# A change to a kernel

A Trainium2 kernel in raw Bass. Each change is traced through the code before it is run; then its result is given, and at the end why.

## The inputs

From the reference program:

~~~python
D_MODEL = 1024
BATCH = 1
SEQ = 1024
DEPTH = 2
CHUNK = 64
QBLOCK = 128
PLE_DIM = 256
EPS = 1e-6
NEG_INF = -1e30
MLA_HEADS = 8
MLA_NOPE = 64
MLA_ROPE = 32
MLA_V = 64
MLA_Q_LORA = 384
MLA_KV_LORA = 256
ROPE_THETA = 10000.0
CHK_HEADS = 8
CHK_DIM = 64
LEFT_CHUNKS = 8
REL_CLIP = 256
FOX_HEADS = 16
FOX_DIM = 64
MLA_WIDTH = MLA_HEADS * MLA_V
CHK_WIDTH = CHK_HEADS * CHK_DIM
FOX_WIDTH = FOX_HEADS * FOX_DIM
AB_SIZES = (MLA_Q_LORA, MLA_KV_LORA, MLA_ROPE, MLA_WIDTH, CHK_WIDTH, CHK_WIDTH, CHK_WIDTH, CHK_WIDTH)
AB_IN = sum(AB_SIZES)
FOX_SIZES = (FOX_WIDTH, FOX_WIDTH, FOX_WIDTH, FOX_WIDTH, FOX_HEADS)
FOX_IN = sum(FOX_SIZES)
N_AB = (DEPTH + 1) // 2
N_FOX = DEPTH // 2
kernel_name = 'hybrid_mla_chunkrel_fox_trunk'
_drawn_inputs = setup_inputs
def setup_inputs(seed: int = 0) -> dict:
    key = jax.random.key(seed)
    ks = jax.random.split(key, 24)
    def nrm(k, shape, scale):
        return jax.random.normal(k, shape, jnp.float32) * scale
    def gain(k, shape):
        return 1.0 + nrm(k, shape, 0.05)
    offsets = jax.random.randint(ks[2], (BATCH, 1), 0, 4096, dtype=jnp.int32)
    positions = offsets + jnp.arange(SEQ, dtype=jnp.int32)[None, :]
    return {
        'x': nrm(ks[0], (BATCH, SEQ, D_MODEL), 1.0),
        'p': nrm(ks[1], (DEPTH, BATCH, SEQ, PLE_DIM), 1.0),
        'positions': positions,
        'norm_g': gain(ks[3], (DEPTH, D_MODEL)),
        'ab_w_in': nrm(ks[4], (N_AB, D_MODEL, AB_IN), D_MODEL ** -0.5),
        'mla_q_norm': gain(ks[5], (N_AB, MLA_Q_LORA)),
        'mla_w_uq': nrm(ks[6], (N_AB, MLA_Q_LORA, MLA_HEADS * (MLA_NOPE + MLA_ROPE)), MLA_Q_LORA ** -0.5),
        'mla_kv_norm': gain(ks[7], (N_AB, MLA_KV_LORA)),
        'mla_w_ukv': nrm(ks[8], (N_AB, MLA_KV_LORA, MLA_HEADS * (MLA_NOPE + MLA_V)), MLA_KV_LORA ** -0.5),
        'mla_q_gain': gain(ks[9], (N_AB, MLA_NOPE + MLA_ROPE)),
        'mla_k_gain': gain(ks[10], (N_AB, MLA_NOPE + MLA_ROPE)),
        'chk_q_gain': gain(ks[11], (N_AB, CHK_DIM)),
        'chk_k_gain': gain(ks[12], (N_AB, CHK_DIM)),
        'chk_rel_bias': nrm(ks[13], (N_AB, CHK_HEADS, 2 * REL_CLIP + 1), 0.1),
        'ab_w_out': nrm(ks[14], (N_AB, MLA_WIDTH + CHK_WIDTH, D_MODEL), (MLA_WIDTH + CHK_WIDTH) ** -0.5),
        'fox_w_in': nrm(ks[15], (N_FOX, D_MODEL, FOX_IN), D_MODEL ** -0.5),
        'fox_b_f': 2.0 + nrm(ks[16], (N_FOX, FOX_HEADS), 0.1),
        'fox_q_gain': gain(ks[17], (N_FOX, FOX_DIM)),
        'fox_k_gain': gain(ks[18], (N_FOX, FOX_DIM)),
        'fox_w_out': nrm(ks[19], (N_FOX, FOX_WIDTH, D_MODEL), FOX_WIDTH ** -0.5),
        'pe_w': nrm(ks[20], (DEPTH, PLE_DIM, D_MODEL), PLE_DIM ** -0.5),
        'pe_gate_norm': gain(ks[21], (DEPTH, D_MODEL)),
        'pe_gate_w': nrm(ks[22], (DEPTH, D_MODEL, D_MODEL), D_MODEL ** -0.5),
    }
def setup_inputs(seed=0):
    import zlib
    import numpy as np
    out = dict(_drawn_inputs(seed))
    spreads = {}
    factors = {'norm_g': 3.229,
     'mla_q_norm': 8.0,
     'mla_kv_norm': 8.0,
     'mla_q_gain': 8.0,
     'mla_k_gain': 8.0,
     'chk_q_gain': 8.0,
     'chk_k_gain': 8.0,
     'chk_rel_bias': 8.0,
     'fox_b_f': 16.186,
     'fox_q_gain': 7.658,
     'fox_k_gain': 7.649,
     'pe_gate_norm': 23.195}
    for name, (base, spread) in spreads.items():
        noise = np.random.default_rng([zlib.crc32(name.encode()), seed]).standard_normal(out[name].shape)
        drawn = base * np.exp(spread * noise) if base else spread * noise
        out[name] = __import__('jax').numpy.asarray(drawn.astype(out[name].dtype))
    for name, factor in factors.items():
        out[name] = (out[name] * factor).astype(out[name].dtype)
    return out
~~~

## The kernel

This version passes the check below. Parts that the changes do not touch are left out, as marked.

~~~python
from contextlib import ExitStack
import numpy as np
import concourse.bass as bass
from concourse import mybir
F32 = mybir.dt.float32
F32R = mybir.dt.float32r
BF16 = mybir.dt.bfloat16
I32 = mybir.dt.int32
ALU = mybir.AluOpType
ACT = mybir.ActivationFunctionType
AX_X = mybir.AxisListType.X
AX_XY = mybir.AxisListType.XY
P = 128
D = 1024
S = 1024
KD = D // P
ST = S // P
HALF = 512
# ... lines 19 to 23 left out
HEADS = 8
NOPE, ROPE, VDIM = 64, 32, 64
QK = NOPE + ROPE
MROWS = QK + 8
QLORA, KVLORA = 384, 256
# ... lines 29 to 33 left out
CLIP = 256
FH = 16
# ... lines 36 to 42 left out
def wait(eng, sem, value):
    if isinstance(value, int) and value <= 0:
        return
    eng.wait_ge(sem, value)
def build(nc, x, p, positions, norm_g, ab_w_in, mla_q_norm, mla_w_uq, mla_kv_norm, mla_w_ukv,
# ... lines 48 to 51 left out
    def dram(name, shape):
        return nc.dram_tensor(name, shape, F32, kind="Internal").ap()
# ... lines 54 to 56 left out
    s_v = dram("s_v", [FH, P, ST, P])
    s_g = dram("s_g", [FH, 64, S])
    s_mq = dram("s_mq", [2, HEADS, QK, S])
    s_mk = dram("s_mk", [2, HEADS, QK, S])
    f_q = dram("f_q", [2, FH, 64, S])
    f_k = dram("f_k", [2, FH, 64, S])
    f_v = dram("f_v", [FH, P, ST, P])
    f_g = dram("f_g", [FH, 64, S])
    s_cum = dram("s_cum", [FH, 3, S])
    s_rel = dram("s_rel", [HEADS, 768])
# ... lines 67 to 72 stand in the diff
            self.stack, self.tag, self.numbers = stack, tag, []
        def sb(self, name, shape, dt=F32):
            return self.stack.enter_context(nc.sbuf_tensor(f"{self.tag}_{name}", shape, dt))
        def ps(self, name, shape, dt=F32):
            return self.stack.enter_context(nc.psum_tensor(f"{self.tag}_{name}", shape, dt))
        def sem(self, name):
            handle = self.stack.enter_context(nc.semaphore(f"{self.tag}_{name}"))
            self.numbers.append(handle.num)
            return handle
# ... lines 82 to 87 left out
    G = Space(top, "g")
    a_hi = G.sb("a_hi", [P, KD, S], F32R)
    a_lo = G.sb("a_lo", [P, KD, S], F32R)
    ident = G.sb("ident", [P, P])
    ident_b = G.sb("ident_b", [P, P], BF16)
    causal = G.sb("causal", [P, P], BF16)
    gcol = G.sb("gcol", [P, 6])
    b_f = G.sb("b_f", [FH, 1])
    one = G.sb("one", [P, ST])
    CHK_Q, CHK_K, FOX_Q, FOX_K, MLA_Q, MLA_K = range(6)
# ... lines 98 to 103 stand in the diff
        q, k, qx, kx = (qk_area[:, b, n, :] for n in range(4))
        if kind == "mla":
            pairs = [(q[0:QK], qs[0]), (k[0:QK], ks[0]), (qx[0:QK], qs[1]), (kx[0:QK], ks[1])]
# ... lines 107 to 111 left out
        if kind == "fox":
# ... lines 113 to 117 left out
    tail_stored = G.sem("tail_stored")
    TAIL = 2
    def first_parts(n):
        part = slice(n * HALF, (n + 1) * HALF)
        return w_raw[:, part], area[:, part], area[:, W_CAP:2 * W_CAP][:, part]
    class Weights:
        def __init__(self, sp, cap, table, early=0, ready=0):
# ... lines 125 to 189 left out
    bias_wrote = G.sem("bias_wrote")
    skewed, rows_stored = G.sem("skewed"), G.sem("rows_stored")
    def stage_ab():
        with ExitStack() as st:
# ... lines 194 to 241 left out
            rows_made = sp.sem("rows_made")
            x_sq, x_inv, x_root, x_made = sp.sem("x_sq"), sp.sem("x_inv"), sp.sem("x_root"), sp.sem("x_made")
            summed = sp.sem("summed")
            squared, inverted, rooted, scaled = (sp.sem(n) for n in ("squared", "inverted", "rooted", "scaled"))
# ... lines 246 to 271 left out
            NU = len(units)
# ... lines 273 to 353 left out
            with nc.Block() as block:
# ... lines 355 to 462 left out
                    def evacuate(u):
                        kind, c, t = units[u]
                        src = acc[:, banks[u][0]:banks[u][-1] + 1, :]
                        act.wait_ge(summed, u + 1)
                        if ("e", u) in outs_at:
                            o = outs_at["e", u]
                            slot_free(o)
                            if kind == "v":
                                nc.scalar.activation(small_of_v(staged[:, o % 4, 0:HALF], False).bitcast(F32R),
                                                     src[:, 0, 0:256].rearrange("q (c b n) -> q c b n", c=2, b=2),
                                                     ACT.Copy).then_inc(out_made, 1)
                                return
                            if kind == "g":
                                nc.scalar.activation(staged[:, o % 4, 0:HALF], src[:, 0, :], ACT.Silu).then_inc(out_made, 1)
                                return
                            heads = src.rearrange("q b (h n) -> q b h n", n=P)
                            nc.scalar.activation(small_of_v(staged[:, o % 4, :], False).bitcast(F32R), v_of(u), ACT.Copy)\
                                .then_inc(out_made, 1)
                            nc.scalar.activation(sq[:, 0:HALF].rearrange("q (b h n) -> q b h n", b=2, h=4),
                                                 heads[:, :, :, 0:NOPE], ACT.Square).then_inc(squared, 1)
                        e = norm_at[u]
                        if kind == "lq":
                            nc.scalar.activation(sq[:, 0:QLORA], src[:, 0, 0:QLORA], ACT.Square,
                                                 accum_out=ss[:, e % 4, 0:1]).then_inc(squared, 1)
                        elif kind == "lk":
                            nc.scalar.activation(kr[:, t, :], src[:, 0, KVLORA:KVLORA + ROPE], ACT.Copy)
                            nc.scalar.activation(sq[:, HALF:HALF + ROPE], src[:, 0, KVLORA:KVLORA + ROPE], ACT.Square,
                                                 accum_out=kr_ss[:, 0, t:t + 1])
                            nc.scalar.activation(sq[:, 0:KVLORA], src[:, 0, 0:KVLORA], ACT.Square,
                                                 accum_out=ss[:, e % 4, 0:1]).then_inc(squared, 1)
                        elif kind == "qk":
                            nc.scalar.activation(sq[:, 0:HALF], src[:, 0, :], ACT.Square).then_inc(squared, 1)
                        elif kind == "mq":
                            nc.scalar.activation(sq[:, 0:768].rearrange("q (b n) -> q b n", b=2), src[:, :, 0:384],
                                                 ACT.Square).then_inc(squared, 1)
                        w = 1 if kind in ("lq", "lk") else 8
                        act.wait_ge(inverted, e + 1)
                        nc.scalar.activation(root[:, e % 4, 0:w], inv[:, e % 4, 0:w], ACT.Sqrt).then_inc(rooted, 1)
# ... lines 501 to 564 left out
                def _(pe):
# ... lines 566 to 607 left out
                    def unit(u, part):
# ... lines 609 to 637 left out
                        else:
                            w_hi, w_lo = wt.halves(c)
                            block, cols = slice(n // 2 * P, (n // 2 + 1) * P), slice(n % 2 * HALF, (n % 2 + 1) * HALF)
                            for k in range(KD):
                                for w, a in ((w_hi, a_hi), (w_hi, a_lo), (w_lo, a_hi)):
                                    last = nc.tensor.matmul(dst, w[:, k, block], a[:, k, cols],
# ... lines 644 to 657 left out
                def _(dve):
# ... lines 659 to 696 left out
                    def evacuate(u):
# ... lines 698 to 700 left out
                        if kind in ("v", "mk"):
# ... lines 702 to 710 left out
                            nc.vector.tensor_tensor(small_of_v(slot, True).bitcast(F32R), src, small_of_v(slot, False),
                                                    ALU.subtract).then_inc(lo_made, 1)
# ... lines 713 to 731 left out
                        nc.vector.reciprocal(inv[:, r, 0:w], ms[:, r, 0:w]).then_inc(inverted, 1)
# ... lines 733 to 764 left out
                        else:
                            by_two = root[:, r, :].rearrange("q (b h) -> q b h", b=2).unsqueeze(3)
                            heads = row.rearrange("q (h n) -> q h n", h=8)
# ... lines 768 to 774 left out
                    def bias_row():
                        dve.wait_ge(rel_in, 16)
                        far = 639 - CLIP
# ... lines 778 to 814 left out
                    def sines():
                        dve.wait_ge(sined, 1)
                        for j in range(2):
# ... lines 818 to 820 left out
                            for a, sign in ((0, -1.0), (1, 1.0)):
                                last = nc.vector.scalar_tensor_tensor(
# ... lines 823 to 842 left out
                    nc.vector.tensor_scalar(rows_of[:, 1, :].rearrange("r (t n) -> r t n", t=ST).bitcast(F32R), diagonal, NEG,
                                            None, ALU.mult).then_inc(rows_made, 1)
                    nc.vector.tensor_copy(ident_b[:], ident[:])
                    for what, n in steps:
# ... lines 847 to 863 left out
                        elif what == "tables" and n == 2:
                            bias_row()
                            sines()
# ... lines 867 to 873 stand in the diff
        NPAIR = heads // 2
        TILES = NT * heads
        fox = kinds[0] == "fox"
        is_chk = [kinds[s // NT] == "chk" for s in range(TILES)]
        first_chk = kinds.index("chk") if "chk" in kinds else heads
        def lowest(s):
            return max(0, s % NT - BAND // P + 1) if is_chk[s] else 0
        def turned(s):
            js = list(range(lowest(s), s % NT + 1))
# ... lines 883 to 890 left out
        for hd in range(1, heads):
# ... lines 892 to 902 left out
        with ExitStack() as st:
            sp = Space(st, tag)
            q, k, qx, kx = (qk_area[:, :, n, :] for n in range(4))
            far = sp.sb("far", [P, 2, NU, 2, 2 * P])
            prob = sp.sb("prob", [P, 3, S])
            extra = None if fox else sp.sb("extra", [P, 2, BAND])
            v = sp.sb("v", [P, 2, ST, P], F32R)
            gate = sp.sb("gate", [P, 2, S])
            gi = sp.sb("gi", [P, S])
            o = sp.sb("o", [P, 2, S])
# ... lines 913 to 920 stand in the diff
            in_qk = [sp.sem("in_qk0"), sp.sem("in_qk1")]
            in_v = [sp.sem("in_v0"), sp.sem("in_v1")]
            in_g = [sp.sem("in_g0"), sp.sem("in_g1")]
            in_x = [sp.sem("in_x0"), sp.sem("in_x1")]
            scored, maxed, exped = sp.sem("scored"), sp.sem("maxed"), sp.sem("exped")
# ... lines 926 to 931 stand in the diff
            last_gi, last_gated, last_hi = sp.sem("last_gi"), sp.sem("last_gated"), sp.sem("last_hi")
            with nc.Block() as block:
                @block.sync
                def _(sync):
                    def load_v(hd):
                        b = hd % 2
                        wait(sync, pv_done, NU * (hd - 1))
                        sync.dma_start(v[:, b].bitcast(F32), v_of(hd)).then_inc(in_v[b], 16)
                    def load_extra(hd):
                        b = hd % 2
                        if hd >= first_chk + 2:
                            sync.wait_ge(maxed, NT * (hd - 1))
                        sync.dma_start(extra[:, b, :], extra_of(hd)).then_inc(in_x[b], 16)
                    def load_gate(m):
                        wait(sync, gi_done, m - 1)
                        sync.dma_start(gate[:, m % 2, :], g_of(m)).then_inc(in_g[m % 2], 16)
                    sync.wait_ge(tail_stored, 16 * TAIL * nth)
                    for hd in range(heads):
                        if hd > 0:
                            wait(sync, scored, NT * (hd - 1))
# ... lines 952 to 957 left out
                    sync.dma_start(w_raw[:, 0:KD * 256].rearrange("q (k n) -> q k n", k=KD),
                                   w_next[:, 0:256].rearrange("(k q) n -> q k n", q=P)).then_inc(pre_w, 16)
                @block.tensor
                def _(pe):
                    def score(s):
                        hd, t = divmod(s, NT)
                        b, lo = hd % 2, lowest(s)
                        mla = kinds[hd] == "mla"
                        if s == 0:
                            pe.wait_ge(pre_qk, pre_value)
                        elif t == 0:
                            pe.wait_ge(in_qk[b], qk_at[hd])
                        if s >= 2:
                            pe.wait_ge(maxed if is_chk[s - 2] else exped, s - 1)
# ... lines 972 to 978 left out
                        for m, (a, kk, r) in enumerate(terms):
# ... lines 980 to 983 left out
                            if fox and m == 0:
                                nc.tensor.matmul(dst[:, dst.shape[1] - 1, w - P:w], ident_b[:], causal[:], start=False, stop=False)
                        ins.then_inc(scored, 1)
                    def turn_p(s):
                        lo = lowest(s)
                        pe.wait_ge(exped, s + 1)
                        for n, js in enumerate(turned(s)):
                            g = piece(s) + n
                            wait(pe, pt_lo_done, g - 1)
                            for m, j in enumerate(js):
# ... lines 994 to 1005 stand in the diff
                        b = hd % 2
                        pe.wait_ge(pt_lo_done, piece(2 * uu + 2))
                        if u == 0:
                            pe.wait_ge(in_v[b], 16 * (hd // 2 + 1))
                        lo0, lo1 = lowest(2 * uu), lowest(2 * uu + 1)
                        js = list(range(lo1, 2 * u + 1)) + [2 * u + 1] + list(range(lo0, lo1))
                        terms = [(j, part) for j in js for part in (pt_hi, pt_lo)]
                        cut = len(js) // 2 * 2
                        for m, (j, part) in enumerate(terms):
                            if (m >= cut) != part_of:
                                continue
                            cols = slice(P, 2 * P) if j == 2 * u + 1 else slice(0, P) if j < lo1 else slice(0, 2 * P)
                            ins = nc.tensor.matmul(pv[:, uu % 2, 0, cols], v[:, b, j, :], part[:, u % 2, j - lo0, cols],
                                                   start=(m == 0), stop=(m == len(terms) - 1))
                        if part_of:
                            ins.then_inc(pv_done, 1)
                    for s in range(TILES + 5):
                        if s < TILES:
                            score(s)
                        if 0 <= s - 2 < TILES:
                            turn_p(s - 2)
# ... lines 1027 to 1046 stand in the diff
                            g = piece(s) + n
                            act.wait_ge(pieces_turned, g + 1)
                            wait(act, pv_done, u - 1)
                            at = js[0] - lowest(2 * u)
# ... lines 1051 to 1062 stand in the diff
                        nc.scalar.activation(a_hi[:, m, :], o[:, m % 2, :], ACT.Copy).then_inc(out_hi, 1)
                    def give_last(u):
                        cols = slice(2 * u * P, 2 * (u + 1) * P)
# ... lines 1066 to 1079 stand in the diff
                        part = s - TILES - 1
                        if 0 <= part < W_READY:
                            raw, hi, _ = first_parts(part)
                            act.wait_ge(pre_w, 16 * nth)
                            nc.scalar.activation(hi, raw, ACT.Copy).then_inc(part_hi, 1)
                @block.vector
                def _(dve):
                    def row_max(s):
                        hd, t = divmod(s, NT)
# ... lines 1089 to 1092 left out
                        if chk:
                            wait(dve, pieces_turned, piece(s - 2) if s >= 3 else 0)
                            wait(dve, exped, s - 3)
                            if t == 0:
                                dve.wait_ge(in_x[b], 16 * ((hd - first_chk) // 2 + 1))
                            nc.vector.tensor_tensor_reduce(out=in_pieces(prob[:, s % 3, :], s),
                                                           in0=in_banks(scores[:, t % 2, :], s),
                                                           in1=in_pieces(extra[:, b, BAND - n:BAND], s), scale=-1.0, scalar=BIG,
                                                           op0=ALU.add, op1=ALU.min, accum_out=r).then_inc(maxed, 1)
                            return
                        if s >= 4:
# ... lines 1104 to 1112 stand in the diff
                            g = piece(s) + n
                            dve.wait_ge(pt_hi_done, g + 1)
                            at = js[0] - lowest(2 * u)
                            where = (slice(None), u % 2, slice(at, at + len(js)), slice((s % 2) * P, (s % 2 + 1) * P))
                            nc.vector.tensor_tensor(pt_lo[where], turn[:, g % 2, 0:len(js), :], pt_hi[where].bitcast(F32),
                                                    ALU.subtract).then_inc(pt_lo_done, 1)
# ... lines 1119 to 1124 stand in the diff
                            .then_inc(o_done, 1)
                    def gate_last(u):
# ... lines 1127 to 1132 stand in the diff
                        dve.wait_ge(last_gi, u + 1)
                        dve.wait_ge(o_done, NU * (heads - 1) + u + 1)
                        nc.vector.tensor_tensor(o[:, m % 2, cols], o[:, m % 2, cols], gi[:, cols], ALU.mult)\
                            .then_inc(last_gated, 1)
                    def give_last(u):
# ... lines 1138 to 1143 stand in the diff
                        if s >= 3 and s % 2 == 1 and s - 2 < TILES:
                            invert((s - 3) // 2)
                        if 0 <= s - 2 < TILES:
                            evacuate(s - 2)
                        if s >= 6 and s % 2 == 0:
                            take_o((s - 6) // 2)
                        part = s - TILES - 1
                        if 0 <= part < W_READY:
                            raw, hi, lo = first_parts(part)
                            dve.wait_ge(part_hi, part + 1)
                            nc.vector.tensor_tensor(lo, raw, hi.bitcast(F32), ALU.subtract)
                        uu = (s - 6) // 2
                        if uu >= NU * (heads - 1):
                            if s % 2 == 0:
                                gate_last(uu % NU)
                            else:
# ... lines 1160 to 1176 stand in the diff
        with ExitStack() as st:
            sp = Space(st, tag)
            w_fox = fox_w_in[0]
            KP = PLE // P
# ... lines 1181 to 1220 left out
            squared, inverted, rooted, scaled = (sp.sem(n) for n in ("squared", "inverted", "rooted", "scaled"))
# ... lines 1222 to 1234 left out
            NU = len(units)
# ... lines 1236 to 1321 left out
            with nc.Block() as block:
# ... lines 1323 to 1390 left out
                def _(act):
                    def slot_free(o):
                        wait(act, stored[o % 4], 16 * sum(stores[o % 4:o:4]))
                    def norm(m):
                        which, n = m // 4, m % 4
                        act.wait_ge(e_added if which else added, 12 + n + 1)
                        for tt in range(2):
                            t = 2 * n + tt
                            nc.scalar.activation(sq[:].bitcast(BF16)[:, tt * D:(tt + 1) * D], h[:, t, :], ACT.Square,
                                                 accum_out=n_ss[:, 0, which * ST + t:which * ST + t + 1]).then_inc(n_sq, 1)
# ... lines 1401 to 1407 left out
                    def evacuate(u):
                        kind, c, t = units[u]
                        if kind == "o":
                            return
                        act.wait_ge(summed, u + 1)
                        src = acc[:, u % 4, :]
                        if kind == "e":
                            g = u - NO
                            wait(act, e_added, g - 1)
                            nc.scalar.activation(gt[:, g % 2, :], src, ACT.Sigmoid).then_inc(gate_done, 1)
                        elif kind == "qk":
                            e = norm_at[u]
                            nc.scalar.activation(sq[:, 0:HALF], src, ACT.Square).then_inc(squared, 1)
                            act.wait_ge(inverted, e + 1)
                            nc.scalar.activation(root[:, e % 4, :], inv[:, e % 4, :], ACT.Sqrt).then_inc(rooted, 1)
                        else:
                            o = outs_at["e", u]
                            slot_free(o)
                            if c == V0:
                                nc.scalar.activation(f_tok[:, t, :], src[:, 256:256 + FH], ACT.Copy).then_inc(f_copied, 1)
                            if kind == "v":
                                nc.scalar.activation(small_of_v(staged[:, o % 4, :], False).bitcast(F32R),
                                                     src[:, 0:256].rearrange("q (c b n) -> q c b n", c=2, b=2),
                                                     ACT.Copy).then_inc(out_made, 1)
                            else:
                                nc.scalar.activation(staged[:, o % 4, :], src, ACT.Silu).then_inc(out_made, 1)
# ... lines 1434 to 1484 left out
                def _(pe):
# ... lines 1486 to 1489 left out
                    def norm_turn(n):
                        pe.wait_ge(n_made, n + 1)
                        for i in range(2):
                            j = jobs_at["nt", n] + i
                            tp_ready(j)
                            for k in range(4):
                                last = nc.tensor.transpose(tp[:, j % 2, k * P:(k + 1) * P],
                                                           ub[:, n % 4, (4 * i + k) * P:(4 * i + k + 1) * P], ident[:])
                            last.then_inc(turned, 1)
                    def p_turn(n):
# ... lines 1500 to 1503 left out
                        for k in range(KP):
                            for tt in range(2):
                                last = nc.tensor.transpose(tp[:, j % 2, (2 * k + tt) * P:(2 * k + tt + 1) * P],
                                                           pr[:, 2 * n + tt, k * P:(k + 1) * P], ident[:])
                        last.then_inc(turned, 1)
                    def turn(u):
# ... lines 1510 to 1513 left out
                        for hp in range(2):
                            for tt in range(2):
                                last = nc.tensor.transpose(tp[:, j % 2, (2 * hp + tt) * P:(2 * hp + tt + 1) * P],
                                                           rows[:, tt, hp * P:(hp + 1) * P], ident[:])
                        last.then_inc(turned, 1)
                    def f_turn():
                        pe.wait_ge(f_copied, ST)
                        for i in range(2):
                            j = jobs_at["f", 0] + i
                            tp_ready(j)
                            for t in range(4):
                                last = nc.tensor.transpose(tp[0:FH, j % 2, t * P:(t + 1) * P], f_tok[:, 4 * i + t, :], ident[:])
                            last.then_inc(turned, 1)
                    def tokens(dst, c, t, m_hi, m_lo, k0, kt, n, by_parts=False):
                        w_hi, w_lo = wt.halves(c)
                        for k in range(kt):
                            if by_parts and k % 2 == 0:
                                wait(pe, wt.lo_done, k // 2 + 1 - W_READY)
                            for a, w in ((m_hi, w_hi), (m_hi, w_lo), (m_lo, w_hi)):
                                last = nc.tensor.matmul(dst, a[:, k, t * P:(t + 1) * P], w[:, k0 + k, 0:n],
# ... lines 1534 to 1536 left out
                    def unit(u, part):
# ... lines 1538 to 1545 left out
                        if kind in ("o", "e", "qk"):
# ... lines 1547 to 1550 left out
                            last = tokens(dst[:, cols], c, 2 * n + part, a_hi, a_lo, 0, KD, 256, u == 0 and part == 0)
                            if kind == "e":
                                if part == 0:
                                    wait(pe, gated, u - NO - 1)
                                last = tokens(pacc[:, u % 2, cols], c, 2 * n + part, p_hi, p_lo, KD, KP, 256)
                            if part == 0:
                                return
                        elif kind == "v":
                            last = tokens(dst[:, 0:table[c][1]], c, n, a_hi, a_lo, 0, KD, table[c][1])
                        else:
                            w_hi, w_lo = wt.halves(c)
                            block, cols = slice(n // 2 * P, (n // 2 + 1) * P), slice(n % 2 * HALF, (n % 2 + 1) * HALF)
                            for k in range(KD):
                                for w, a in ((w_hi, a_hi), (w_hi, a_lo), (w_lo, a_hi)):
                                    last = nc.tensor.matmul(dst, w[:, k, block], a[:, k, cols],
                                                            start=(k == 0 and w is w_hi and a is a_hi),
                                                            stop=(k == KD - 1 and w is w_lo))
                        last.then_inc(summed, 1)
# ... lines 1569 to 1582 left out
                def _(dve):
# ... lines 1584 to 1588 left out
                    def norm(m):
# ... lines 1590 to 1593 left out
                        nc.vector.reciprocal(n_ss[:, 2, at], n_ss[:, 1, at]).then_inc(n_inv, 1)
# ... lines 1595 to 1603 left out
                    def split(s, lo, src, hi):
                        dve.wait_ge(tp_hi, s + 1)
                        nc.vector.tensor_tensor(lo, src, hi.bitcast(F32), ALU.subtract).then_inc(tp_lo, 1)
                    def turn(u):
# ... lines 1608 to 1611 left out
                        nc.vector.scalar_tensor_tensor(out=staged_lo[:, o % 4, :], in0=tp[:, j % 2, :],
                                                       scalar=gcol[:, at:at + 1], in1=staged[:, o % 4, :], op0=ALU.mult,
                                                       op1=ALU.subtract).then_inc(lo_made, 1)
                    def evacuate(u):
                        kind, c, t = units[u]
                        rows = slice(2 * t, 2 * t + 2)
                        if kind == "v":
                            o = outs_at["e", u]
                            dve.wait_ge(out_made, o + 1)
                            nc.vector.tensor_tensor(small_of_v(staged[:, o % 4, :], True).bitcast(F32R),
                                                    acc[:, u % 4, 0:256].rearrange("q (c b n) -> q c b n", c=2, b=2),
                                                    small_of_v(staged[:, o % 4, :], False), ALU.subtract)\
                                .then_inc(lo_made, 1)
                        if kind == "o":
                            dve.wait_ge(summed, u + 1)
                            if c == O0:
                                dve.wait_ge(h_in[t], 16)
                            at = h[:, rows, 256 * c:256 * (c + 1)]
                            nc.vector.tensor_tensor(at, two(acc, u % 4), at, ALU.add).then_inc(added, 1)
                        elif kind == "e":
                            g = u - NO
                            dve.wait_ge(gate_done, g + 1)
                            nc.vector.tensor_tensor(gt[:, g % 2, :], pacc[:, u % 2, :], gt[:, g % 2, :], ALU.mult)\
                                .then_inc(gated, 1)
                            dve.wait_ge(gated, g + 1)
                            at = h[:, rows, 256 * (c - E0):256 * (c - E0 + 1)]
                            nc.vector.tensor_tensor(at, at, two(gt, g % 2), ALU.add).then_inc(e_added, 1)
                        elif kind == "qk":
                            e = norm_at[u]
                            r = e % 4
                            dve.wait_ge(squared, e + 1)
                            link(nc.vector.tensor_reduce(ss[:, r, :], sq[:, 0:HALF].rearrange("q (h n) -> q h n", h=8),
                                                         AX_X, ALU.add))
                            link(nc.vector.tensor_scalar(ms[:, r, :], ss[:, r, :], 1.0 / FD, EPS, ALU.mult, ALU.add))
                            nc.vector.reciprocal(inv[:, r, :], ms[:, r, :]).then_inc(inverted, 1)
                            dve.wait_ge(rooted, e + 1)
                            if e >= 2:
                                dve.wait_ge(turned, jobs_at["t", order_of_norm[e - 2]] + 1)
                            nc.vector.tensor_tensor(y[:, e % 2, :].rearrange("q (h n) -> q h n", h=8),
                                                    acc[:, u % 4, :].rearrange("q (h n) -> q h n", h=8),
                                                    root[:, r, :].unsqueeze(2).to_broadcast([P, 8, FD]), ALU.mult)\
                                .then_inc(scaled, 1)
                    def sum_gates(part):
# ... lines 1655 to 1659 left out
                        elif part == 3:
                            dve.wait_ge(f_act, 3)
                            dve.wait_ge(f_dve, 1)
                            nc.vector.tensor_tensor(e, e, z, ALU.subtract).then_inc(f_dve, 1)
# ... lines 1664 to 1670 left out
                        elif part == 6:
                            dve.wait_ge(f_dve, 4)
                            nc.vector.tensor_tensor(neg_cum, neg_cum, c_hi, ALU.subtract).then_inc(f_dve, 1)
# ... lines 1674 to 1676 left out
                        elif part == 8:
                            dve.wait_ge(f_dve, 6)
                            nc.vector.tensor_tensor(neg_cum, neg_cum, c_mid, ALU.subtract).then_inc(f_dve, 1)
# ... lines 1680 to 1704 left out
    def part(src, at=0):
        return lambda n: src[n + at]
    def split_head(src):
        return lambda n: src[:, n]
    with top, nc.allow_non_contiguous_dma(reason="gains, a column each"):
        pairs_g = s_g.rearrange("(c h) q n -> c (h q) n", h=2)
        pairs_fg = f_g.rearrange("(c h) q n -> c (h q) n", h=2)
        stage_ab()
# ... lines 1713 to 1722 stand in the diff
        "fox_w_in", "fox_b_f", "fox_q_gain", "fox_k_gain", "fox_w_out", "pe_w", "pe_gate_norm", "pe_gate_w"]
def kernel(**inputs):
    import concourse.bacc as bacc
# ... lines 1726 to 1737 left out
~~~

## The check

Each version is built for the chip and then run in the instruction-level simulator with its race detector on. The run must end, and the outputs must be finite and agree with the reference within bounds. A version can fail by a data race, a semaphore race, a deadlock, NaN or inf, wrong values, a read of memory that it has not written, or a refusal by the build. The simulator fills memory that was never written with NaN and refuses most reads of bytes that still belong to an earlier tile.

## Change 1, to the kernel above

~~~diff
--- before.py
+++ after.py
@@ -67,6 +67,7 @@
     s_rep = dram("s_rep", [HEADS, P, 768])
     m_chunk = dram("m_chunk", [2, ST, S])
     m_ones = dram("m_ones", [3, S])
+    s_inv = dram("s_inv", [FH, S])
     s_bias = dram("s_bias", [HEADS, P, BAND])
     class Space:
         def __init__(self, stack, tag):
@@ -98,6 +99,7 @@
     area = G.sb("area", [P, 12 * S], F32R)
     w_raw = G.sb("w_raw", [P, 3 * S])
     pre_qk, pre_w = G.sem("pre_qk"), G.sem("pre_w")
+    inv_out, inv_in = G.sem("inv_out"), G.sem("inv_in")
     qk_area = area[:, 0:8 * S].rearrange("r (b i n) -> r b i n", b=2, i=4)
     QK_LOADS = {"mla": 7, "chk": 6, "fox": 8}
     def load_qk(sync, kind, b, qs, ks, extra, come):
@@ -867,7 +869,7 @@
                         elif what == "tables":
                             roped()
             sp.end()
-    def stage_attention(tag, kinds, q_of, k_of, v_of, g_of, extra_of, pre_value, w_next, nth):
+    def stage_attention(tag, kinds, q_of, k_of, v_of, g_of, extra_of, pre_value, w_next, nth, inv_from):
         NT = ST
         NU = NT // 2
         heads = len(kinds)
@@ -913,8 +915,9 @@
             pt_hi = area[:, 8 * S:12 * S].rearrange("q (u j n) -> q u j n", u=2, j=S // P)
             pt_lo = sp.sb("pt_lo", [P, 2, S // P, 2 * P], F32R)
             neg_max = sp.sb("neg_max", [P, 4])
-            total = sp.sb("total", [P, 4, 2])
-            inverse = sp.sb("inverse", [P, 4, 2])
+            total = sp.sb("total", [P, 2, NT])
+            inverse = sp.sb("inverse", [P, 2, P])
+            inv_rows = sp.sb("inv_rows", [NT, 2, P])
             scores = sp.ps("scores", [P, 2, S])
             turn = sp.ps("turn", [P, 2, 4, P])
             pv = sp.ps("pv", [P, 2, 2, 2 * P])
@@ -926,6 +929,7 @@
             pieces_turned = sp.sem("pieces_turned")
             pt_hi_done, pt_lo_done = sp.sem("pt_hi_done"), sp.sem("pt_lo_done")
             inverted, spread, pv_done = sp.sem("inverted"), sp.sem("spread"), sp.sem("pv_done")
+            inv_turned, rows_made = sp.sem("inv_turned"), sp.sem("rows_made")
             far_done, gi_done, o_done = sp.sem("far_done"), sp.sem("gi_done"), sp.sem("o_done")
             gated, out_hi, out_lo = sp.sem("gated"), sp.sem("out_hi"), sp.sem("out_lo")
             part_hi = sp.sem("part_hi")
@@ -994,12 +998,15 @@
                                 last = nc.tensor.transpose(turn[:, g % 2, m, :], prob[:, s % 3, (j - lo) * P:(j - lo + 1) * P],
                                                            ident[:])
                             last.then_inc(pieces_turned, 1)
-                    def spread_sums(uu):
-                        wait(pe, o_done, uu - 1)
-                        pe.wait_ge(inverted, uu + 1)
+                    def turn_inverse(hd):
+                        pe.wait_ge(inverted, hd + 1)
+                        nc.tensor.transpose(pv[:, (NU - 1) % 2, 1, 0:P], inverse[:, hd % 2, :], ident[:]).then_inc(inv_turned, 1)
+                    def spread_sums(u):
+                        pe.wait_ge(inverted, heads + u)
                         for i in range(2):
-                            last = nc.tensor.transpose(pv[:, uu % 2, 1, i * P:(i + 1) * P],
-                                                       inverse[:, uu % 4, i:i + 1].to_broadcast([P, P]), ident[:])
+                            last = nc.tensor.transpose(pv[:, u % 2, 1, i * P:(i + 1) * P],
+                                                       inverse[:, (heads - 1) % 2, 2 * u + i:2 * u + i + 1].to_broadcast([P, P]),
+                                                       ident[:])
                         last.then_inc(spread, 1)
                     def times_v(uu, part_of):
                         hd, u = divmod(uu, NU)
@@ -1027,20 +1034,27 @@
                         if s >= 5 and s % 2 == 1:
                             times_v((s - 5) // 2, True)
                         if 4 <= s < TILES + 4 and s % 2 == 0:
-                            spread_sums((s - 4) // 2)
-                            times_v((s - 4) // 2, False)
+                            uu = (s - 4) // 2
+                            wait(pe, o_done, uu - 1)
+                            if uu >= NU * (heads - 1):
+                                spread_sums(uu % NU)
+                            elif uu % NU == NU - 1:
+                                turn_inverse(uu // NU)
+                            times_v(uu, False)
                 @block.scalar
                 def _(act):
                     def exp(s):
                         t, chk = s % NT, is_chk[s]
                         act.wait_ge(maxed, s + 1)
+                        if t == 0:
+                            wait(act, inverted, s // NT - 1)
                         if not chk:
                             wait(act, pieces_turned, piece(s - 2) if s >= 3 else 0)
                         p = in_pieces(prob[:, s % 3, :], s)
                         src = p if chk else in_banks(scores[:, t % 2, :], s)
                         nc.scalar.activation(p, src, ACT.Exp, bias=neg_max[:, s % 4:s % 4 + 1],
                                              scale=-1.0 if chk else 1.0,
-                                             accum_out=total[:, s // 2 % 4, s % 2:s % 2 + 1]).then_inc(exped, 1)
+                                             accum_out=total[:, s // NT % 2, t:t + 1]).then_inc(exped, 1)
                     def evacuate(s):
                         u = s // 2
                         for n, js in enumerate(turned(s)):
@@ -1051,12 +1065,15 @@
                             nc.scalar.activation(pt_hi[:, u % 2, at:at + len(js), (s % 2) * P:(s % 2 + 1) * P],
                                                  turn[:, g % 2, 0:len(js), :], ACT.Copy).then_inc(pt_hi_done, 1)
                     def take_far(uu):
-                        b, m = uu // NU % 2, uu // (2 * NU)
+                        b, m, u = uu // NU % 2, uu // (2 * NU), uu % NU
+                        last = uu >= NU * (heads - 1)
                         act.wait_ge(pv_done, uu + 1)
-                        act.wait_ge(spread, uu + 1)
+                        if last:
+                            act.wait_ge(spread, u + 1)
                         if uu % (2 * NU) == 0:
                             wait(act, out_lo, m - 1)
-                        nc.scalar.activation(far[64 * b:64 * b + 64, m % 2, uu % NU], pv[64 - 64 * b:P - 64 * b, uu % 2],
+                        what = slice(0, 2 if last else 1)
+                        nc.scalar.activation(far[64 * b:64 * b + 64, m % 2, u, what], pv[64 - 64 * b:P - 64 * b, uu % 2, what],
                                              ACT.Copy).then_inc(far_done, 1)
                     def give(m):
                         act.wait_ge(gated, m + 1)
@@ -1066,14 +1083,14 @@
                         act.wait_ge(last_gated, u + 1)
                         nc.scalar.activation(a_hi[:, NPAIR - 1, cols], o[:, (NPAIR - 1) % 2, cols], ACT.Copy).then_inc(last_hi, 1)
                     for s in range(TILES + 6):
+                        if 0 <= s - 2 < TILES:
+                            evacuate(s - 2)
                         if s >= 6 and s % 2 == 0:
                             take_far((s - 6) // 2)
-                        if 0 <= s - 2 < TILES:
-                            evacuate(s - 2)
                         if s < TILES:
                             exp(s)
                         m = s // (2 * NT) - 1
-                        if s % (2 * NT) == 9 and 0 <= m < NPAIR - 1:
+                        if s % (2 * NT) == 12 and 0 <= m < NPAIR - 1:
                             give(m)
                         if s % 2 == 1 and (s - 7) // 2 >= NU * (heads - 1):
                             give_last((s - 7) // 2 % NU)
@@ -1104,9 +1121,16 @@
                             dve.wait_ge(exped, s - 3)
                         nc.vector.tensor_reduce(r, in_banks(scores[:, t % 2, :], s), AX_XY, ALU.max, negate=True).then_inc(maxed, 1)
                     def invert(uu):
+                        hd, u = divmod(uu, NU)
+                        b = hd % 2
+                        tiles = slice(0, NT)
+                        if hd == heads - 1:
+                            tiles = slice(2 * u, 2 * u + 2)
+                        elif u < NU - 1:
+                            return
                         dve.wait_ge(exped, 2 * uu + 2)
-                        wait(dve, spread, uu - 3)
-                        nc.vector.reciprocal(inverse[:, uu % 4, :], total[:, uu % 4, :]).then_inc(inverted, 1)
+                        wait(dve, inv_turned, hd - 1)
+                        nc.vector.reciprocal(inverse[:, b, tiles], total[:, b, tiles]).then_inc(inverted, 1)
                     def evacuate(s):
                         u = s // 2
                         for n, js in enumerate(turned(s)):
@@ -1119,6 +1143,11 @@
                     def take_o(uu):
                         hd, u = divmod(uu, NU)
                         b, m = hd % 2, hd // 2
+                        if u == NU - 1 and hd < heads - 1:
+                            dve.wait_ge(pv_done, uu + 1)
+                            dve.wait_ge(inv_turned, hd + 1)
+                            wait(dve, inv_out, 16 * (inv_from + hd - 1))
+                            nc.vector.tensor_copy(inv_rows[:, b, :], pv[0:NT, uu % 2, 1, 0:P]).then_inc(rows_made, 1)
                         r, cols = slice(64 * b, 64 * b + 64), slice(2 * u * P, 2 * (u + 1) * P)
                         dve.wait_ge(far_done, uu + 1)
                         nc.vector.tensor_tensor(o[r, m % 2, cols], pv[r, uu % 2, 0, :], far[r, m % 2, u, 0, :], ALU.add)\
@@ -1127,6 +1156,7 @@
                         m, cols = NPAIR - 1, slice(2 * u * P, 2 * (u + 1) * P)
                         if u == 0:
                             dve.wait_ge(in_g[m % 2], 16 * (m // 2 + 1))
+                            dve.wait_ge(inv_in, 16 * (inv_from + heads - 1))
                             wait(dve, gated, m)
                         nc.vector.tensor_tensor(gi[:, cols], gate[:, m % 2, cols], far[:, m % 2, u, 1, :], ALU.mult)\
                             .then_inc(last_gi, 1)
@@ -1138,6 +1168,7 @@
                         m, cols = NPAIR - 1, slice(2 * u * P, 2 * (u + 1) * P)
                         dve.wait_ge(last_hi, u + 1)
                         nc.vector.tensor_tensor(a_lo[:, m, cols], o[:, m % 2, cols], a_hi[:, m, cols].bitcast(F32), ALU.subtract)
+                    nc.vector.memset(inverse[:], 0.0)
                     for s in range(TILES + 6):
                         if s < TILES:
                             row_max(s)
@@ -1160,17 +1191,33 @@
                                 give_last(uu % NU)
                 @block.gpsimd
                 def _(pool):
+                    def spread_inverse(hd):
+                        b, m = hd % 2, hd // 2
+                        pool.wait_ge(rows_made, hd + 1)
+                        pool.dma_start(s_inv[hd].rearrange("(t q) -> t q", q=P), inv_rows[:, b, :]).then_inc(inv_out, 16)
+                        pool.wait_ge(inv_out, 16 * (inv_from + hd + 1))
+                        wait(pool, gi_done, m - 1)
+                        pool.dma_start(far[64 * b:64 * b + 64, m % 2, :, 1, :],
+                                       s_inv[hd:hd + 1].rearrange("o (u n) -> o u n", u=NU).to_broadcast([64, NU, 2 * P]))\
+                            .then_inc(inv_in, 16)
+                    def small_parts(m):
+                        pool.wait_ge(out_hi, m + 1)
+                        nc.gpsimd.tensor_tensor(a_lo[:, m, :], o[:, m % 2, :], a_hi[:, m, :].bitcast(F32), ALU.subtract).then_inc(out_lo, 1)
                     for m in range(NPAIR - 1):
+                        spread_inverse(2 * m)
+                        if m > 0:
+                            small_parts(m - 1)
+                        spread_inverse(2 * m + 1)
                         pool.wait_ge(in_g[m % 2], 16 * (m // 2 + 1))
-                        pool.wait_ge(far_done, 2 * NU * (m + 1))
+                        pool.wait_ge(inv_in, 16 * (inv_from + 2 * m + 2))
                         wait(pool, gated, m)
                         nc.gpsimd.tensor_tensor(in_units(gi[:]), in_units(gate[:, m % 2, :]), far[:, m % 2, :, 1, :], ALU.mult)\
                             .then_inc(gi_done, 1)
                         pool.wait_ge(gi_done, m + 1)
                         pool.wait_ge(o_done, 2 * NU * (m + 1))
                         nc.gpsimd.tensor_tensor(o[:, m % 2, :], o[:, m % 2, :], gi[:], ALU.mult).then_inc(gated, 1)
-                        pool.wait_ge(out_hi, m + 1)
-                        nc.gpsimd.tensor_tensor(a_lo[:, m, :], o[:, m % 2, :], a_hi[:, m, :].bitcast(F32), ALU.subtract).then_inc(out_lo, 1)
+                    spread_inverse(heads - 2)
+                    small_parts(NPAIR - 2)
             sp.end()
     def stage_oe(tag, layer, w_out, residual):
         more = layer == 0
@@ -1713,10 +1760,10 @@
         mq, mk, cq, ck = (split_head(src) for src in (s_mq, s_mk, s_q, s_k))
         stage_attention("ab", ["mla"] * HEADS + ["chk"] * HEADS,
                         lambda n: mq(n) if n < HEADS else cq(n - HEADS), lambda n: mk(n) if n < HEADS else ck(n - HEADS),
-                        part(s_v), part(pairs_g), part(s_bias, -HEADS), 16 * QK_LOADS["mla"], ab_w_out[0], 1)
+                        part(s_v), part(pairs_g), part(s_bias, -HEADS), 16 * QK_LOADS["mla"], ab_w_out[0], 1, 0)
         stage_oe("m", 0, ab_w_out[0], x[0].rearrange("(t q) n -> t q n", q=P))
         stage_attention("fox", ["fox"] * FH, split_head(f_q), split_head(f_k), part(f_v), part(pairs_fg), part(s_cum),
-                        16 * (QK_LOADS["mla"] + QK_LOADS["fox"]), fox_w_out[0], 2)
+                        16 * (QK_LOADS["mla"] + QK_LOADS["fox"]), fox_w_out[0], 2, FH - 1)
         stage_oe("t", 1, fox_w_out[0], s_h)
 _INS = ["x", "p", "positions", "norm_g", "ab_w_in", "mla_q_norm", "mla_w_uq", "mla_kv_norm", "mla_w_ukv",
         "mla_q_gain", "mla_k_gain", "chk_q_gain", "chk_k_gain", "chk_rel_bias", "ab_w_out",
~~~

### Trace

1. The hunks in order.
   - DRAM `s_inv` [16,1024] is new, as are global semaphores `inv_out` and `inv_in` and argument `inv_from` (0, then 15).
   - `total` becomes [P,2,8], `inverse` [P,2,128], and `inv_rows` [8,2,128] is new. Semaphores `inv_turned` and `rows_made` are new.
   - PE: `turn_inverse` runs for heads 0..14 and `spread_sums(u)` only for head 15. The `o_done` wait moves into the loop.
   - ACT: `exp` gains a wait on `inverted`. `take_far` copies one half except for the last head. `evacuate` now precedes `take_far`. `give` moves from 9 to 12.
   - DVE: `invert` runs per head, `take_o` copies rows from `pv`, `gate_last` waits on `inv_in`, and `inverse` is zeroed.
   - Pool: a round trip through DRAM into `far[...,1,:]`, and `small_parts` is delayed.

2. Space. The large G buffers take 32768·2+49152+12288 = 126976 bytes per partition, and the small ones 512+256+256+24+4+32 = 1084.
   - The stage, with BAND 640 (`s_rel` is 768 wide), takes far 16384, prob 12288, extra 5120, v 8192, gate 8192, gi 4096, o 8192, pt_lo 16384, neg_max 16, total 64, inverse 1024, inv_rows 1024: 80976.
   - The sum is 209036 against about 212,800 usable. About 3.8 KB remains, before any small padding or buffers on left-out lines.
   - PSUM is scores 4 banks, turn 2, pv 2: unchanged.

3. Who writes `inverse` before the full [128,128] transpose? The memset covers all columns, then `reciprocal` writes columns 0:8.
   - Head 0: `invert(3)` at DVE s=9 waits `exped` 8 and raises `inverted` to 1. `turn_inverse(0)` waits for 1 at PE s=10.
   - The memset precedes the first `row_max`, whose `maxed` feeds `exped`, which the reciprocal awaits. The FIFO DVE stream plus that chain order the two writes and PE's read. Columns 8:128 are zero, so no NaN enters the transpose.

4. Counts of `inverted`: heads 0..14 give 15, and head 15 gives one per pair, 16..19. `spread_sums(u)` waits `heads + u` = 16+u, which matches.
   - Reuse of `inverse`: head 2 waits `inv_turned` 1, meaning head 0 was read. Head 15 waits 14, meaning head 13 was read.
   - Reuse of `total`: `exp` of head 2, t=0 waits `inverted` 1, after head 0's reciprocal. Head 15 waits 14. Both close.

5. Values. The transpose puts tile t's inverse for token q at row t, column q. `pv[0:8]` is copied and stored "(t q)", then read as (u n) with n=256, which is token 256u+n. Destination `far[64b:64b+64, m%2, :, 1, :]` is [64,4,256], the source shape. Head hd uses half b=hd%2, as `take_far` did. The layout agrees.

6. DMA ordering. The store waits `rows_made` hd+1. The load waits `inv_out` 16(inv_from+hd+1), the full count that the Trainium skill's DMA page requires. Only one `inv_out` DMA is in flight at a time.
   - `inv_in` may have two in flight, but the wait is for the total of both: 32 for m=0. At the end DVE waits 240.
   - In the second stage the base is 15 earlier DMAs on each semaphore, and the first store ends at 256 = 16(15+1). `inv_rows` reuse at head 2 waits 16 in stage one and 256 in stage two, which is head 0's store in each. No count is off.

7. `far` slot 1 reuse. `spread_inverse` waits `gi_done` m-1, so the multiply of m-2 has read it. For head 15 ACT writes slot 1 itself, on partitions 64:128. Pair 7's first `take_far` waits `out_lo` 6, which follows pool's multiply for m=5. `gate_last(0)` waits `inv_in` 240 for partitions 0:64, and `take_o` just before waited `far_done` for the rest. Removing pool's `far_done` wait leaves slot 1 guarded by `inv_in`, and slot 0 reaches `o` through `o_done`.

8. Can the delayed `small_parts` lock the engines? `take_far(16)` at ACT s=38 needs `out_lo` 1. Pool reaches `small_parts(0)` after `spread_inverse(2)`, whose `rows_made` 3 comes from `take_o(11)` at s=28, where ACT's `take_far(11)` stands. `give(0)` also stands at s=28, after it, and needs `gated` 1, which rests on `o_done` 8 from s=20.
   - Middle, m=6: `take_far(48)` at s=102 needs `out_lo` 5, available from s=92.
   - End: `give(6)` is at s=124; head 14's rows come from `take_o(59)` at s=124, and `gate_last(0)` at s=126 waits on them. No cycle.

9. Does moving ACT's `evacuate` ahead of `take_far` lock? `evacuate(2k-2)` needs `pv_done` k-2, raised by PE at s=2k-1, and `pieces_turned`, issued at PE s=2k before its wait for `o_done` k-3. Neither needs the later `take_far(k-3)`.

10. `pv` bank 1 against PE. `turn_inverse` follows `o_done` uu-1, so ACT and DVE have finished uu-2 and any earlier row copy, which precedes that `o_done` on DVE. The copy waits both `inv_turned` and `pv_done` uu+1, so PE is not writing the other half. `times_v` with start clears bits, not the transposed data, as the Trainium skill's PSUM page states.

11. `pv` bank 1 against ACT. For odd heads `take_far` reads partitions 0:64 of this bank after `pv_done` uu+1. The DVE copy reads partitions 0:8 after the same count, ahead of `far_done`. With ACT's new order, `pt_hi_done` no longer implies that `take_far` ended, so the two reads are unordered.
    - The Trainium skill's PSUM page counts read against read in one bank and quadrant as a collision on silicon. No byte is written by either, so no value race exists in the ordinary sense.
    - The passing `stage_ab` also has both engines read one accumulator: ACT raises `out_made` and then squares it, and DVE subtracts from it. Its DVE waits are left out, so this does not settle the point. The question stays open.

12. Weighing. Counts, shapes, reuse and progress all hold, and space fits on the printed figures. The riskiest new access is `tensor_copy(inv_rows..., pv[0:NT, ...])`. Its data is closed by `dve.wait_ge(inv_turned, hd + 1)` and PE's writes by `dve.wait_ge(pv_done, uu + 1)`, but its overlap with ACT's read is not closed. A failure would be the bank conflict. Since both sides only read, a narrow pass is the forecast.

Verdict before the run: it passes the check (chance of passing: 56 in 100).

### Result

The version failed with a data race.

~~~text
PsumBankConflict: PSUM bank conflict (core 0): DVE READ(ab_pv) and the earlier Activation READ(ab_pv) both use PSUM bank 7, partitions 0-31, and nothing orders them: the earlier instruction is Activation instruction #325 and engine DVE is only synchronized with Activation instructions through #324.
Prior Instruction I-7234 : ACT Activation wait:S[ab_pv_done]>=8 out=[dt.float32@ab_far_set+263680:[[4096, 64], [1, 256]]] in=[dt.float32@ab_pv_set+512:[[1024, 64], [1, 256]], 0, 1, 0] func=ActivationFunctionType.Copy  update:S[ab_far_done]++1
Current Instruction I-8292 : DVE TensorCopy wait:S[ab_inv_turned]>=2 out=[dt.float32@ab_inv_rows_set+128:[[256, 8], [1, 128]]] in=[dt.float32@ab_pv_set+768:[[1024, 8], [1, 128]]]  update:S[ab_rows_made]++1
~~~

## Trying a fix

Step 11 found this fault. `ab_pv_done` >= 8 names `take_far(7)` of head 1, Activation #325; `ab_inv_turned` >= 2 names DVE's row copy. DVE, synchronized only through #324, must await `far_done` 8 before reading bank 7.

~~~diff
--- before.py
+++ after.py
@@ -1145,5 +1145,5 @@
                         b, m = hd % 2, hd // 2
                         if u == NU - 1 and hd < heads - 1:
-                            dve.wait_ge(pv_done, uu + 1)
+                            dve.wait_ge(far_done, uu + 1)
                             dve.wait_ge(inv_turned, hd + 1)
                             wait(dve, inv_out, 16 * (inv_from + hd - 1))
~~~

The row copy now follows ACT's read in every head, and `far_done` also carries ACT's `pv_done` wait, so PE's writes stay ordered. The following add waited for the same count already, so DVE gains no new dependency and rows still precede `o_done`. No count or space changes. The remaining risk is a fault that the early stop hid: the DRAM round trip, the `far` strides shared with DMA, or the second stage's bases. Chance of passing: 84 in 100.

The patched version passed the check.

The run confirms that the order closes the conflict and that no later part of change 1 fails the check; the patched version was not run on a chip. The patch cures the fault and gives up the overlap of the row copy with ACT's read. For even heads, whose ACT read covers partitions 64 to 127, that order is more than the quadrant rule needs. In the units that copy rows, the second `far_done` wait is now redundant. No other printed line needs the same repair.

## Why change 1 failed

The deciding rule is the one from the PSUM page that step 11 cites: one engine at a time in a bank and 32-partition quadrant, reads included. Before the change `take_o` first touched `pv` after `far_done`, so its read always followed ACT's.

A chip could be harmed too, if the two reads overlap in time: that page measured a ScalarE read against a VectorE read raising the error and mostly returning wrong data.

The trace in hindsight. Step 11 found the exact pair, then discounted it: "No byte is written by either, so no value race exists in the ordinary sense." The rule cited in the same step includes reads, and the check counts such a pair as a data race.

The detour to `stage_ab` settled nothing, because another stage's accumulator says nothing about the order of these two lines. Step 12 then wrote that the overlap "is not closed" and still forecast a pass; an access left open in an identified bank and quadrant should have ranked first.

Step 10's statement about PE holds. The recounts of `inverted`, `inv_out` and the late `small_parts` in steps 4, 6 and 8 also hold, and the patched version passed with all of them untouched.

To carry over. When a change adds a PSUM access or moves one, compare its bank and 32-partition quadrants with every other engine's accesses, reads included, for both head parities, and see that something orders each pair that shares a bank and quadrant. A shared producer semaphore releases both readers together and orders neither.
